# A change to a kernel

A Trainium2 kernel in Tile for eight cores. Each change is traced through the code before it is run; then its result is given, and at the end why.

## The inputs

From the reference program:

~~~python
D_MODEL = 2048
BATCH = 1
SEQ = 256
DEPTH = 1
RWKV_WIDTH = 1024
RWKV_HEAD_DIM = 64
RWKV_HEADS = RWKV_WIDTH // RWKV_HEAD_DIM
DECAY_LORA = 64
ICLR_LORA = 64
GN_EPS = 64e-5
MOBA_WIDTH = 1024
MOBA_HEAD_DIM = 64
MOBA_HEADS = MOBA_WIDTH // MOBA_HEAD_DIM
MOBA_BLOCK = 256
MOBA_TOPK = 3
QUERY_CHUNK = 16
RMS_EPS = 1e-6
NEG_INF = -1e30
IN_SPLITS = (RWKV_WIDTH, RWKV_WIDTH, RWKV_WIDTH, RWKV_WIDTH, DECAY_LORA, ICLR_LORA,
             MOBA_WIDTH, MOBA_WIDTH, MOBA_WIDTH, MOBA_WIDTH, D_MODEL, D_MODEL)
IN_COLS = 4 * RWKV_WIDTH + DECAY_LORA + ICLR_LORA + 4 * MOBA_WIDTH + 2 * D_MODEL
kernel_name = "hybrid_rwkv7_moba_gated_block"
_first_inputs = setup_float32
_narrow_inputs = setup_float32
~~~

The reference program's inputs, by name, type and shape, before any split over the cores:

~~~text
x: bfloat16 [1, 256, 2048]
norm_w: bfloat16 [1, 2048]
w_in: bfloat16 [1, 2048, 12416]
mu_r: bfloat16 [1, 1024]
mu_k: bfloat16 [1, 1024]
mu_v: bfloat16 [1, 1024]
mu_w: bfloat16 [1, 64]
mu_a: bfloat16 [1, 64]
w0: bfloat16 [1, 1024]
w_decay_up: bfloat16 [1, 64, 1024]
a0: bfloat16 [1, 1024]
w_iclr_up: bfloat16 [1, 64, 1024]
k_k: bfloat16 [1, 1024]
k_a: bfloat16 [1, 1024]
r_k: bfloat16 [1, 1024]
gn_w: bfloat16 [1, 1024]
gn_b: bfloat16 [1, 1024]
q_norm_w: bfloat16 [1, 64]
k_norm_w: bfloat16 [1, 64]
w_proj_rwkv: bfloat16 [1, 1024, 2048]
w_proj_moba: bfloat16 [1, 1024, 2048]
w_out: bfloat16 [1, 2048, 2048]
~~~

## The kernel

This version passes the check below. Parts that the changes do not touch are left out, as marked.

~~~python
import contextlib
import numpy as np
import ml_dtypes
import concourse.bass as bass
import concourse.tile as tile
from concourse import mybir
ALL8 = ("core_a", "core_b", "hbm")
BF = mybir.dt.bfloat16
F32 = mybir.dt.float32
I32 = mybir.dt.int32
U16 = mybir.dt.uint16
AL = mybir.AluOpType
AF = mybir.ActivationFunctionType
AX = mybir.AxisListType
T = 256
KT = 16
CDEC = float(np.exp(-0.5))
def input_shard_spec():
    spec = {}
    for n in ("mu_r", "mu_k", "mu_v", "w0", "a0", "k_k", "k_a", "r_k", "gn_w", "gn_b"):
        spec[n] = (None, ALL8)
    for n in ("w_decay_up", "w_iclr_up", "w_proj_rwkv", "w_proj_moba", "w_out"):
        spec[n] = (None, None, ALL8)
    return spec
# ... lines 25 to 44 left out
    return np.concatenate(c, axis=1).astype(ml_dtypes.bfloat16)
def kernel(tc, ins, outs):
    nc = tc.nc
    out = outs[0]
    V, S, G, P = nc.vector, nc.scalar, nc.gpsimd, nc.tensor
# ... lines 50 to 57 left out
    ):
        def st(shape, dt, name):
            return sb.tile(shape, dt, name=name)
        def pmm(shape, name, dt=F32):
            return ps.tile(shape, dt, name=name, tag="mm", bufs=2)
        def pc(shape, name, dt=F32):
            return ps.tile(shape, dt, name=name, tag="c", bufs=2)
        def pt(shape, name, dt=F32):
            return ps.tile(shape, dt, name=name, tag="t", bufs=2)
# ... lines 67 to 77 left out
        ) as cc:
            sem_of = dict(zip([id(t) for t in shared], cc.sems))
            def gather(dst, src, pat):
                sem = sem_of[id(dst)]
                inc = cc.remote_dma_broadcast_einops(dst[:], src[:], remote_sem=sem, repeat=pat)
                cc.wait_inc(sem, inc, acquire=[dst[:]])
# ... lines 84 to 100 left out
            def vrow(eng, n):
                t, i = (rowsB, early.index(n)) if n in early else (rowsC, late.index(n))
                if n in ("q_norm_w", "k_norm_w"):
                    eng.dma_start(out=t[i:i + 1, :].rearrange("p (a b) -> p a b", a=2),
                                  in_=ins[n][0:1, :].unsqueeze(1).broadcast_to([1, 2, 64]))
                elif n == "mu_l":
                    eng.dma_start(out=t[i:i + 1, 0:64], in_=ins["mu_w"][0:1, :])
                    eng.dma_start(out=t[i:i + 1, 64:128], in_=ins["mu_a"][0:1, :])
                else:
                    eng.dma_start(out=t[i:i + 1, :], in_=ins[n][0:1, :])
            def wload(name, base, width, dyn=True, cut=1):
                t = st([128, KT, width], BF, name)
                for i in range(cut):
                    ks = slice(i * KT // cut, (i + 1) * KT // cut)
                    src = win[:, ks, bass.ds(pid * width + base, width)] if dyn else win[:, ks, base:base + width]
                    nc.sync.dma_start(out=t[:, ks], in_=src)
                return t
# ... lines 118 to 141 left out
            for h in range(2):
# ... lines 143 to 146 left out
                for n in (("mu_v",), ("gn_w", "gn_b", "q_norm_w", "k_norm_w"))[h]:
                    vrow(nc.sync, n)
            w_r = wload("w_r", 0, 128)
            w_v = wload("w_v", 2048, 128)
            w_q = wload("w_q", 4224, 128)
            w_kq = wload("w_kq", 5248, 128)
            w_za = wload("w_za", 3072, 128)
# ... lines 154 to 156 left out
            w_m = st([128, 8, 256], BF, "w_m")
            nc.sync.dma_start(out=w_m[:], in_=ins["w_proj_moba"][0].rearrange("(kt p) n -> p kt n", p=128))
            w_r2 = st([128, 8, 256], BF, "w_r2")
            nc.sync.dma_start(out=w_r2[:], in_=ins["w_proj_rwkv"][0].rearrange("(kt p) n -> p kt n", p=128))
            w_o = st([128, KT, 256], BF, "w_o")
            nc.sync.dma_start(out=w_o[:], in_=ins["w_out"][0].rearrange("(kt p) n -> p kt n", p=128))
            xo = st([128, 2, 256], BF, "xo")
            nc.sync.dma_start(out=xo[:], in_=x[:, bass.ds(pid * 256, 256)].rearrange("(tt p) f -> p tt f", p=128))
            nhalf = st([128, 8], F32, "nhalf")
            V.memset(nhalf[:], -0.5)
            PE, DVE, ACT, POOL = (mybir.EngineType.PE, mybir.EngineType.DVE, mybir.EngineType.Activation,
                                  mybir.EngineType.Pool)
# ... lines 169 to 172 left out
            X = ps.tile([128, 3, 2, 64], F32, name="X", tag="X", bufs=1)
# ... lines 174 to 184 left out
            def sumsq(eng, tt, h):
                sl = xs[:, tt, 1024 * h:1024 * h + 1024]
                if eng is S:
                    S.activation(out=sqj[:, 0], in_=sl, func=AF.Square, accum_out=ss[:, tt, h:h + 1])
                else:
                    V.tensor_tensor_reduce(out=sqj[:, 1], in0=sl, in1=sl, scale=1.0, scalar=0.0,
                                           op0=AL.mult, op1=AL.add, accum_out=ss[:, tt, h:h + 1])
            def rsqrt_pool(src, n, scale, eps, name):
                v = st([128, n], F32, f"{name}_v")
                V.tensor_scalar(out=v[:], in0=src, scalar1=scale, scalar2=eps, op0=AL.mult, op1=AL.add)
                r = st([128, n], F32, f"{name}_r")
                G.tensor_tensor(out=r[:], in0=v[:], in1=nhalf[:, 0:n], op=AL.pow)
                return r
            def rsqrt_dve(v, n, name):
                r = st([128, n], F32, f"{name}_r")
                t = st([128, n], F32, f"{name}_t")
                V.tensor_scalar(out=r[:].bitcast(I32), in0=v[:].bitcast(I32), scalar1=-0.5, scalar2=1597463007.0,
                                op0=AL.mult, op1=AL.add)
                for _ in range(2):
                    V.tensor_tensor(out=t[:], in0=r[:], in1=r[:], op=AL.mult)
                    V.scalar_tensor_tensor(out=t[:], in0=t[:], scalar=-0.5, in1=v[:], op0=AL.mult, op1=AL.mult)
                    V.scalar_tensor_tensor(out=r[:], in0=t[:], scalar=1.5, in1=r[:], op0=AL.add, op1=AL.mult)
                return r
            sumsq(V, 0, 0)
            sumsq(S, 1, 0)
            vpsA = pc([128, 16], "vpsA", BF)
            P.transpose(out=vpsA[:], in_=rowsA[:], identity=ident[0:16, 0:16])
            gv = st([128, 16], F32, "gv")
            V.tensor_copy(out=gv[:], in_=vpsA[:])
            hT = [None] * KT
            def pz(shape, name, dt=F32):
                return ps.tile(shape, dt, name=name, tag="Z", bufs=1)
            TPS = (pc, pmm, pt, pt, pc, pz, pc, pt)
            def transposed(q, eng):
                tp = TPS[q]([128, 2, T], f"tp{q}")
                for tt in range(2):
                    for j in range(2):
                        kt = q * 2 + j
                        P.matmul(tp[:, j, tt * 128:(tt + 1) * 128], lhsT=xs[:, tt, kt * 128:(kt + 1) * 128],
                                 rhs=ident[:], start=True, stop=True)
                ht = st([128, 2, T], BF, f"hT{q}")
                if eng is S:
                    for j in range(2):
                        S.activation(out=ht[:, j], in_=tp[:, j], func=AF.Copy,
                                     scale=gv[:, 2 * q + j:2 * q + j + 1])
                else:
                    V.tensor_tensor(out=ht[:], in0=tp[:],
                                    in1=gv[:, 2 * q:2 * q + 2].unsqueeze(2).broadcast_to([128, 2, T]), op=AL.mult)
                hT[2 * q:2 * q + 2] = [ht[:, 0], ht[:, 1]]
            for q in range(4):
                transposed(q, V)
# ... lines 236 to 238 left out
                transposed(q, eng)
            vx = st([128, 2], F32, "vx")
            G.tensor_tensor(out=vx[:], in0=ss[:, :, 0], in1=ss[:, :, 1], op=AL.add)
            G.tensor_scalar(out=vx[:], in0=vx[:], scalar1=1.0 / 2048, scalar2=1e-6, op0=AL.mult, op1=AL.add)
            rstd = st([128, 2], F32, "rstd")
            G.tensor_tensor(out=rstd[:], in0=vx[:], in1=nhalf[:, 0:2], op=AL.pow)
            def proj(w, name, c0=0):
                acc = pmm([128, T], name)
                for kt in range(KT):
                    P.matmul(acc[:], lhsT=w[:, kt, c0:c0 + 128], rhs=hT[kt], start=kt == 0, stop=kt == KT - 1)
                    yield
                return acc
            def proj_tok(w, name):
                acc = pmm([128, 2, 128], name)
                for kt in range(KT):
                    for tt in range(2):
                        P.matmul(acc[:, tt], lhsT=hT[kt][:, tt * 128:(tt + 1) * 128], rhs=w[:, kt],
                                 start=kt + tt == 0, stop=kt == KT - 1, skip_group_check=True)
                    yield
                return acc
            def scaled(acc, name):
                p = st([128, T], F32, f"p_{name}")
                V.tensor_tensor(out=p[:], in0=acc[:], in1=rB[:], op=AL.mult)
                return p
            def shifted(acc, dst, name, omu, mu):
                p = scaled(acc, name)
                V.tensor_scalar(out=dst[:], in0=p[:], scalar1=omu, scalar2=None, op0=AL.mult)
                V.scalar_tensor_tensor(out=dst[:, 1:T], in0=p[:, 0:T - 1], scalar=mu, in1=dst[:, 1:T],
                                       op0=AL.mult, op1=AL.add)
            def advance(gen, n):
                for _ in range(n):
                    next(gen)
            def finished(gen):
                while True:
                    try:
                        next(gen)
                    except StopIteration as e:
                        return e.value
            thb = st([128, 2, T], F32, "th_gb")
            tha = st([128, 2, T], F32, "th_ga")
            def do_gb():
                accs = [pmm([128, T], f"acc_gb{cg}") for cg in range(2)]
                for half in range(2):
                    for cg in range(2):
                        for kt in range(8 * half, 8 * half + 8):
                            P.matmul(accs[cg][:], lhsT=w_gb[:, kt, cg * 128:cg * 128 + 128], rhs=hT[kt],
                                     start=kt == 0, stop=kt == KT - 1)
                            yield
                        if half:
                            p = scaled(accs[cg], f"gb{cg}")
                            S.activation(out=thb[:, cg], in_=p[:], func=AF.Tanh, scale=0.5)
            def do_ga():
                for cg in range(2):
                    p = scaled((yield from proj(w_ga, f"acc_ga{cg}", cg * 128)), f"ga{cg}")
                    S.activation(out=tha[:, cg], in_=p[:], func=AF.Tanh, scale=0.5)
            rS, rk = st([128, T], F32, "rS"), st([128, T], BF, "rk")
            qkw = st([128, 1], F32, "qkw")
            def do_r():
                vecC = columns(columns_pe(rowsC, 1), 1)
                col.update({n: vecC[:, i:i + 1] for i, n in enumerate(late)})
                one_minus("mu_r", "mu_v")
                G.tensor_tensor(out=qkw[:], in0=col["q_norm_w"], in1=col["k_norm_w"], op=AL.mult)
                acc = yield from proj(w_r, "acc_r")
                shifted(acc, rS, "rS", om["mu_r"][:], col["mu_r"])
                V.tensor_tensor(out=RA[:, :, 1], in0=rS[:].rearrange("p (c t) -> p c t", c=2), in1=Ei[:, :, 1:129],
                                op=AL.mult)
                V.scalar_tensor_tensor(out=rk[:], in0=rS[:], scalar=col["r_k"], in1=k2[:], op0=AL.mult, op1=AL.mult)
            vS = st([128, T], BF, "vS")
            def do_v():
                acc = yield from proj(w_v, "acc_v")
                shifted(acc, vS, "vS", om["mu_v"][:], col["mu_v"])
            ms = st([128, 8], F32, "ms")
            raws = []
            def do_tok(i, nm, w):
                acc = yield from proj_tok(w, f"acc_{nm}")
                rw = st([128, 4, 64], F32, f"raw_{nm}")
                S.copy(out=rw[:], in_=acc[:].rearrange("p a (h d) -> p (a h) d", h=2))
                sq_ = st([128, 4, 64], F32, f"sq_{nm}")
                G.tensor_tensor(out=sq_[:], in0=rw[:], in1=rw[:], op=AL.mult)
                V.tensor_reduce(out=ms[:, 4 * i:4 * i + 4], in_=sq_[:], axis=AX.X, op=AL.add)
                raws.append(rw)
            zs, gz = st([128, T], F32, "zs"), st([128, T], F32, "gz")
            def do_za():
                p = scaled((yield from proj(w_za, "acc_za")), "za")
                thz = st([128, T], F32, "thz")
                S.activation(out=thz[:], in_=p[:], func=AF.Tanh, scale=0.5)
                V.scalar_tensor_tensor(out=zs[:], in0=thz[:], scalar=1.0, in1=p[:], op0=AL.add, op1=AL.mult)
                S.activation(out=gz[:], in_=zs[:], func=AF.Copy, scale=col["gn_w"])
            vB = st([128, 2, 128], BF, "vB")
            def do_vq():
                acc = yield from proj_tok(w_vq, "vacc")
                for tt in range(2):
                    S.activation(out=vB[:, tt], in_=acc[:, tt], func=AF.Copy, scale=rstd[:, tt:tt + 1])
            zsb = st([128, T], F32, "zsb")
            def do_zb():
                p = scaled((yield from proj(w_zb, "acc_zb")), "zb")
                thzb = st([128, T], F32, "thzb")
                S.activation(out=thzb[:], in_=p[:], func=AF.Tanh, scale=0.5)
                V.scalar_tensor_tensor(out=zsb[:], in0=thzb[:], scalar=1.0, in1=p[:], op0=AL.add, op1=AL.mult)
            jobs = [("gb", do_gb()), ("r", do_r()), ("v", do_v()), ("q", do_tok(0, "q", w_q)),
                    ("k", do_tok(1, "k", w_kq)), ("za", do_za()), ("vq", do_vq()), ("zb", do_zb()), ("ga", do_ga())]
            def fill(n):
                while n and jobs:
                    try:
                        next(jobs[0][1])
                        n -= 1
                    except StopIteration:
                        jobs.pop(0)
            def need(name):
                while any(nm == name for nm, _ in jobs):
                    finished(jobs.pop(0)[1])
            def idle(n):
                for _ in range(n):
                    P.matmul(X[:].rearrange("p a b c -> p (a b c)"), lhsT=zer[:, 0:128], rhs=zer[:], start=False,
                             stop=False, skip_group_check=True)
            def columns_pe(rows, n):
                vps = (pc, pt)[n]([128, 8], f"vps{n}", BF)
                P.transpose(out=vps[:], in_=rows[:], identity=ident[0:8, 0:8])
                return vps
            def columns(vps, n):
                vec = st([128, 8], F32, f"vec{n}")
                V.tensor_copy(out=vec[:], in_=vps[:])
                return vec
            gl = proj(w_l, "acc_l")
            advance(gl, 9)
            vps0 = columns_pe(rowsB, 0)
            rps = pt([128, T], "rps")
            advance(gl, 3)
            for tt in range(2):
                dg = st([128, 128], F32, f"dg{tt}")
                S.activation(out=dg[:], in_=ident[:], func=AF.Copy, scale=rstd[:, tt:tt + 1])
                P.matmul(rps[:, tt * 128:(tt + 1) * 128], lhsT=ones[:], rhs=dg[:], start=True, stop=True)
            rB = st([128, T], F32, "rB")
            S.copy(out=rB[:], in_=rps[:])
            vec = columns(vps0, 0)
            col = {n: vec[:, i:i + 1] for i, n in enumerate(early)}
            om = {}
            def one_minus(*ns):
                for n in ns:
                    om[n] = st([128, 1], F32, f"om_{n}")
                    G.tensor_scalar(out=om[n][:], in0=col[n], scalar1=-1.0, scalar2=1.0, op0=AL.mult, op1=AL.add)
            one_minus("mu_l")
            hw = st([128, 2], F32, "hw")
            G.tensor_scalar(out=hw[:], in0=vec[:, 0:2], scalar1=0.5, scalar2=None, op0=AL.mult)
            one_minus("mu_k")
            kkh = st([128, 1], F32, "kkh")
            G.tensor_scalar(out=kkh[:], in0=col["k_k"], scalar1=-0.5, scalar2=None, op0=AL.mult)
            ka = st([128, 2], F32, "ka")
            G.tensor_scalar(out=ka[:, 0:1], in0=col["k_a"], scalar1=0.5, scalar2=None, op0=AL.mult)
            G.tensor_scalar(out=ka[:, 1:2], in0=col["k_a"], scalar1=-0.5, scalar2=1.0, op0=AL.mult, op1=AL.add)
            NA0 = [st([128, 2, 2, 64], BF, f"NA0{h}") for h in range(2)]
            for h in range(2):
                G.memset(NA0[h][:], 0.0)
            acc = finished(gl)
            xl = st([128, T], F32, "xl")
            shifted(acc, xl, "xl", om["mu_l"][:], col["mu_l"])
            xwa = st([128, T], BF, "xwa")
            S.activation(out=xwa[0:64], in_=xl[0:64], func=AF.Tanh)
            V.tensor_copy(out=xwa[64:128], in_=xl[64:128])
            gk = proj(w_k, "acc_k")
            advance(gk, 12)
            ups = pc([128, T], "ups")
            P.matmul(ups[:], lhsT=wup[0:64, :], rhs=xwa[0:64, :], start=True, stop=True)
            aps_ = pc([128, T], "aps_")
            P.matmul(aps_[:], lhsT=wup[64:128, :], rhs=xwa[64:128, :], start=True, stop=True)
            acc = finished(gk)
            tu = st([128, T], F32, "tu")
            S.activation(out=tu[:], in_=ups[:], func=AF.Tanh, scale=0.5, bias=hw[:, 0:1])
            ta = st([128, T], F32, "ta")
            S.activation(out=ta[:], in_=aps_[:], func=AF.Tanh, scale=0.5, bias=hw[:, 1:2])
            kf = st([128, T], F32, "kf")
            G.tensor_scalar(out=kf[:], in0=ta[:], scalar1=ka[:, 0:1], scalar2=ka[:, 1:2], op0=AL.mult, op1=AL.add)
            M0 = [[st([128, 3, 128], BF, f"M0{c}{h}") for h in range(2)] for c in range(2)]
            for h in range(2):
                for c in range(2):
                    G.memset(M0[c][h][:], 0.0)
            kS = st([128, T], F32, "kS")
            pk = scaled(acc, "kS")
            V.tensor_tensor_scan(out=cs[:, 1:T + 1], data0=one[:], data1=tu[:], initial=0.0, op0=AL.add, op1=AL.add)
            refs = st([128, 5], F32, "refs")
            V.tensor_scalar(out=refs[:, 0:2], in0=cs[:, 64:193:128], scalar1=CDEC / 2, scalar2=None, op0=AL.mult)
            V.tensor_scalar(out=refs[:, 2:4], in0=cs[:, 64:193:128], scalar1=-CDEC / 2, scalar2=None, op0=AL.mult)
            V.tensor_scalar(out=kS[:], in0=pk[:], scalar1=om["mu_k"][:], scalar2=None, op0=AL.mult)
            V.scalar_tensor_tensor(out=kS[:, 1:T], in0=pk[:, 0:T - 1], scalar=col["mu_k"], in1=kS[:, 1:T],
                                   op0=AL.mult, op1=AL.add)
            Ei = st([128, 2, 129], F32, "Ei")
            En = st([128, 2, 128], F32, "En")
            def e_pos(c):
                S.activation(out=Ei[:, c], in_=cs[:, c * 128:c * 128 + 129], func=AF.Exp, scale=-CDEC / 2,
                             bias=refs[:, c:c + 1])
            def e_neg(c):
                S.activation(out=En[:, c], in_=cs[:, c * 128 + 1:c * 128 + 129], func=AF.Exp, scale=CDEC / 2,
                             bias=refs[:, 2 + c:3 + c])
            e_pos(0)
            e_pos(1)
            ksq = st([128, T], BF, "ksq")
            S.activation(out=ksq[:], in_=kS[:], func=AF.Square, scale=col["k_k"])
            e_neg(0)
            e_neg(1)
            b2 = st([128, T], F32, "b2")
            V.scalar_tensor_tensor(out=b2[:], in0=ta[:], scalar=1.0, in1=kS[:], op0=AL.add, op1=AL.mult)
            kss = pc([128, 2, 2], "kss")
            idle(4)
            fill(5)
            idle(2)
            for c in range(2):
                P.matmul(kss[:, c], lhsT=ksq[:, c * 128:(c + 1) * 128], rhs=ones_b[:, ::64], start=True, stop=True)
            kmx = st([128, 4], F32, "kmx")
            V.tensor_scalar(out=kmx[:], in0=kss[:].rearrange("p a b -> p (a b)"), scalar1=1e-24, scalar2=None,
                            op0=AL.max)
            rec = st([128, 4, 64], BF, "rec")
            V.reciprocal(out=kmx[:], in_=kmx[:])
            V.tensor_copy(out=rec[:], in_=kmx[:].unsqueeze(2).broadcast_to([128, 4, 64]))
            RA = st([128, 2, 2, 128], BF, "RA")
            V.scalar_tensor_tensor(out=RA[:, :, 0], in0=kS[:].rearrange("p (c t) -> p c t", c=2), scalar=col["k_k"],
                                   in1=Ei[:, :, 0:128], op0=AL.mult, op1=AL.mult)
            fill(4)
            rbc = pc([128, 2, 128], "rbc")
            for c in range(2):
                P.matmul(rbc[:, c], lhsT=rec[:, 2 * c:2 * c + 2].rearrange("p a b -> p (a b)"), rhs=ident[:], start=True,
                         stop=True)
            P.matmul(X[:, 2], lhsT=RA[:, 1, 0], rhs=ident[:], start=False, stop=False, skip_group_check=True)
            b3 = st([128, 2, 128], F32, "b3")
            V.scalar_tensor_tensor(out=b3[:], in0=b2[:].rearrange("p (c t) -> p c t", c=2), scalar=kkh[:], in1=rbc[:],
                                   op0=AL.mult, op1=AL.mult)
            Bt = st([128, 2, 128], BF, "Bt")
            V.tensor_tensor(out=Bt[:], in0=b3[:], in1=En[:], op=AL.mult)
            fill(6)
            lo, hi = slice(0, 64), slice(64, 128)
            N21 = st([64, 2, 2, 64], BF, "N21")
            for h in range(2):
                hs = slice(h * 64, h * 64 + 64)
                pN = pt([64, 2, 64], f"pN{h}")
                pA = pc([128, 2, 2, 64], f"pA{h}")
                for c in range(2):
                    for bs in (lo, hi):
                        P.matmul(pA[bs, c, 0], lhsT=RA[hs, c, 0, bs], rhs=Bt[hs, c, bs], start=True, stop=True)
                        P.matmul(pA[bs, c, 1], lhsT=Bt[hs, c, bs], rhs=RA[hs, c, 0, bs], start=True, stop=True)
                    P.matmul(pN[:, c], lhsT=Bt[hs, c, lo], rhs=RA[hs, c, 0, hi], start=True, stop=True)
                V.copy_predicated(out=NA0[h][:], mask=blk64.rearrange("p c (k j) -> p c k j", k=2), data=pA[:])
                S.copy(out=N21[:, h], in_=pN[:])
            Zp = ps.tile([128, 2, 2, 64], F32, name="Zp", tag="Z", bufs=1)
            Z1 = st([128, 2, 2, 64], BF, "Z1")
            for h in range(2):
                V.tensor_tensor(out=Z1[:, h], in0=NA0[h][:, :, 1], in1=eye64.unsqueeze(1).broadcast_to([128, 2, 64]),
                                op=AL.add)
            S.activation(out=refs[:, 4:5], in_=refs[:, 1:2], func=AF.Exp, scale=-1.0, bias=refs[:, 0:1])
            head.close()
            k2 = st([128, T], F32, "k2")
            Kt = st([128, 2, 128], BF, "Kt")
            NA = NA0
            Zs = Z1
            for lev in range(6):
                nx = [None, None]
                if lev < 5:
                    k = 2 if lev < 4 else 1
                    for h in range(2):
                        fill(1)
                        sq = pc([128, 2, 2, 64], f"sq{lev}{h}")
                        nx[h] = lv.tile([128, 2, 2, 64], BF, name=f"NA{lev + 1}_{h}", tag=f"NA{h}")
# ... lines 499 to 504 left out
                        if h:
                            V.tensor_copy(out=nx[h][:, :, 0:k], in_=sq[:, :, 0:k])
                        else:
                            S.copy(out=nx[h][:, :, 0:k], in_=sq[:, :, 0:k])
                if lev == 0:
                    P.matmul(Zp[:], lhsT=ident[:], rhs=Z1[:], start=True, stop=False, skip_group_check=True)
                    V.tensor_tensor(out=k2[:], in0=kf[:], in1=kS[:], op=AL.mult)
                    V.tensor_tensor(out=Kt[:], in0=k2[:].rearrange("p (c t) -> p c t", c=2), in1=En[:], op=AL.mult)
                if lev > 1:
                    Zs = lv.tile([128, 2, 2, 64], BF, name=f"Zs{lev}", tag="Zs")
                    S.copy(out=Zs[:], in_=Zp[:])
                if lev:
                    if lev == 5:
                        fill(4)
                    for h in range(2):
                        for c in range(2):
                            for bs in (lo, hi):
                                P.matmul(Zp[bs, h, c], lhsT=NA[h][bs, c, 0], rhs=Zs[bs, h, c], start=False,
                                         stop=lev == 5, skip_group_check=True)
                NA = nx
            Zf = st([128, 2, 2, 64], BF, "Zf")
            S.copy(out=Zf[:], in_=Zp[:])
            need("r")
            fill(3)
            tkp = pt([128, 2, 128], "tkp", BF)
            P.transpose(out=tkp[:, 0], in_=Bt[:, 0], identity=ident[:])
            P.transpose(out=tkp[:, 1], in_=Kt[:, 0], identity=ident[:])
            tok = st([128, 2, 128], BF, "tok")
            S.copy(out=tok[:], in_=tkp[:])
            fill(9)
            for c in range(2):
                for h in range(2):
                    hs = slice(h * 64, h * 64 + 64)
                    pp = pt([128, 3, 128], f"pp{c}{h}")
                    P.matmul(pp[:, 0:2], lhsT=Kt[hs, c], rhs=RA[hs, c], start=True, stop=True)
                    P.matmul(pp[:, 2], lhsT=Bt[hs, c], rhs=RA[hs, c, 1], start=True, stop=True)
                    V.copy_predicated(out=M0[c][h][:], mask=upper, data=pp[:])
                    fill(4)
            need("v")
            fill(2)
            vcp = pt([128, 2, 128], "vcp")
            for c in range(2):
                P.matmul(vcp[:, c], lhsT=vS[:, c * 128:(c + 1) * 128], rhs=cent, start=True, stop=True)
            Vc = st([128, 2, 128], BF, "Vc")
            S.copy(out=Vc[:], in_=vcp[:])
            Up = ps.tile([128, 3, 2, 64], F32, name="Up", tag="Z", bufs=1)
            P.matmul(Up[:].rearrange("p a b c -> p (a b c)"), lhsT=zer[:, 0:128], rhs=zer[:], start=True, stop=False,
                     skip_group_check=True)
            bps = pt([128, T], "bps")
            P.matmul(bps[:], lhsT=ones_b, rhs=rk[:], start=True, stop=True)
            bon = st([128, T], F32, "bon")
            V.tensor_tensor(out=bon[:], in0=bps[:], in1=vS[:], op=AL.mult)
            fill(3)
            for c in range(2):
                for h in range(2):
# ... lines 560 to 562 left out
            U = st([128, 3, 2, 64], BF, "U")
            def evac(dst, src, bs):
                S.copy(out=dst[bs], in_=src[bs])
            for bs in (lo, hi):
                evac(Gs, X, bs)
                fill(4)
                for h in range(2):
                    P.matmul(Up[bs, 0, h], lhsT=Zf[bs, h, 0], rhs=Gs[bs, 0, h], start=False, stop=True,
# ... lines 571 to 574 left out
                evac(U, Up, bs)
                fill(4)
                if bs is lo:
                    for h in range(2):
# ... lines 579 to 591 left out
            V.scalar_tensor_tensor(out=Sbd[:], in0=spm[:], scalar=refs[:, 4:5], in1=ones_b, op0=AL.mult, op1=AL.mult)
            fill(4)
            P.matmul(Up[:, 1], lhsT=W1T[:], rhs=Sbd[:], start=False, stop=True, skip_group_check=True)
            U1 = st([128, 2, 64], BF, "U1")
            V.tensor_copy(out=U1[:], in_=Up[:, 1])
            Us = [U[:, 0], U1[:]]
            def Ymm(c):
                Y = pc([128, 2, 64], f"Y{c}")
                if c:
                    P.matmul(Y[:], lhsT=RA[:, 1, 1], rhs=Sbd[:], start=True, stop=False, skip_group_check=True)
                for h in range(2):
                    hs = slice(h * 64, h * 64 + 64)
                    P.matmul(Y[:, h], lhsT=M0[c][h][:, 1], rhs=Vc[:, c, hs], start=c == 0, stop=False,
                             skip_group_check=True)
                    P.matmul(Y[:, h], lhsT=M0[c][h][:, 2], rhs=Us[c][:, h], start=False, stop=True,
                             skip_group_check=True)
                ysq = st([128, 64], BF, f"ysq{c}")
                yss = st([128, 2], F32, f"yss{c}")
                for h in range(2):
                    S.activation(out=ysq[:], in_=Y[:, h], func=AF.Square, accum_out=yss[:, h:h + 1])
                yr = rsqrt_pool(yss[:], 2, 1.0 / 64, 64e-5, f"yr{c}")
                yn = st([128, 2, 64], BF, f"yn{c}")
                V.tensor_tensor(out=yn[:], in0=Y[:], in1=yr[:].unsqueeze(2).broadcast_to([128, 2, 64]), op=AL.mult)
                return yn
            yn0 = Ymm(0)
            fill(4)
            yn1 = Ymm(1)
            need("k")
            ev = st([128, 8], F32, "ev")
            V.tensor_scalar(out=ev[:].rearrange("p (i t h) -> p i t h", i=2, t=2),
                            in0=vx[:].unsqueeze(1).unsqueeze(3).broadcast_to([128, 2, 2, 2]), scalar1=1e-6,
                            scalar2=None, op0=AL.mult)
            V.scalar_tensor_tensor(out=ev[:], in0=ms[:], scalar=1.0 / 64, in1=ev[:], op0=AL.mult, op1=AL.add)
            rr = rsqrt_dve(ev, 8, "rr")
            nts = []
            for i, nm in enumerate(("q", "k")):
                nt = st([128, 4, 64], BF, f"nt_{nm}")
                V.tensor_tensor(out=nt[:], in0=raws[i][:],
                                in1=rr[:, 4 * i:4 * i + 4].unsqueeze(2).broadcast_to([128, 4, 64]), op=AL.mult)
                nts.append(nt)
            need("za")
            fill(2)
            bz = st([128, T], F32, "bz")
            V.scalar_tensor_tensor(out=bz[:], in0=bon[:], scalar=col["gn_b"], in1=zs[:], op0=AL.add, op1=AL.mult)
            def ya_out(c, yn):
                ytp = pc([128, 128], f"ytp{c}", BF)
                P.transpose(out=ytp[:], in_=yn[:].rearrange("p a b -> p (a b)"), identity=ident[:])
                cl = slice(c * 128, (c + 1) * 128)
                y1 = st([128, 128], F32, f"y1{c}")
                V.tensor_tensor(out=y1[:], in0=ytp[:], in1=gz[:, cl], op=AL.mult)
                V.tensor_tensor(out=ya_loc[c][:], in0=y1[:], in1=bz[:, cl], op=AL.add)
                gather(ya_all[c], ya_loc[c], "R p f -> S p R f")
            ya_out(0, yn0)
            fill(4)
            ya_out(1, yn1)
            fill(4)
            qk = []
            for nm, nt in zip("qk", nts):
                tp_ = pt([128, 2, 128], f"tp_{nm}", BF)
                for tt in range(2):
                    P.transpose(out=tp_[:, tt], in_=nt[:, 2 * tt:2 * tt + 2].rearrange("p a b -> p (a b)"),
                                identity=ident[:])
                o_ = st([128, T], BF, f"o_{nm}")
                if nm == "q":
                    S.activation(out=o_[:], in_=tp_[:].rearrange("p a b -> p (a b)"), func=AF.Copy, scale=qkw[:])
                else:
                    S.copy(out=o_[:], in_=tp_[:].rearrange("p a b -> p (a b)"))
                qk.append(o_)
            qn, kn = qk
            fill(6)
            pes = []
            for h in range(2):
                hs = slice(h * 64, h * 64 + 64)
                sp = pt([128, 384], f"sp{h}")
                P.matmul(sp[:, 0:128], lhsT=qn[hs, 0:128], rhs=kn[hs, 0:128], start=True, stop=False)
                P.matmul(sp[:, 0:128], lhsT=ident[:], rhs=causal, start=False, stop=True)
# ... lines 668 to 670 left out
                mx = st([128, 2], F32, f"mx{h}")
                V.reduce_max(out=mx[:, 0:1], in_=sp[:, 0:128], axis=AX.X)
                V.reduce_max(out=mx[:, 1:2], in_=sp[:, 128:384], axis=AX.X)
                nm_ = st([128, 2], F32, f"nm{h}")
                V.tensor_scalar(out=nm_[:], in0=mx[:], scalar1=-0.125, scalar2=None, op0=AL.mult)
                pe = st([128, 384], BF, f"pe{h}")
                sm = st([128, 2], F32, f"sm{h}")
                S.activation(out=pe[:, 0:128], in_=sp[:, 0:128], func=AF.Exp, scale=0.125, bias=nm_[:, 0:1],
                             accum_out=sm[:, 0:1])
                S.activation(out=pe[:, 128:384], in_=sp[:, 128:384], func=AF.Exp, scale=0.125, bias=nm_[:, 1:2],
# ... lines 681 to 726 left out
            wrm = ps.tile([128, 256], F32, name="wrm", tag="X", bufs=1)
# ... lines 728 to 742 left out
~~~

## The check

Each version is built for the chip and then run in the instruction-level simulator with its race detector on. The run must end, and the outputs must be finite and agree with the reference within bounds. A version can fail by a data race, a semaphore race, a deadlock, NaN or inf, wrong values, a read of memory that it has not written, or a refusal by the build. The simulator fills memory that was never written with NaN and refuses most reads of bytes that still belong to an earlier tile. Tile gives a tile its slot at its first write; tiles of one tag take their slots in the order in which the code first writes them, while other ready work may be reordered; a deadlock over slots is found when the kernel is built.

## Change 1, to the kernel above

~~~diff
--- before.py
+++ after.py
@@ -195,16 +195,6 @@
                 r = st([128, n], F32, f"{name}_r")
                 G.tensor_tensor(out=r[:], in0=v[:], in1=nhalf[:, 0:n], op=AL.pow)
                 return r
-            def rsqrt_dve(v, n, name):
-                r = st([128, n], F32, f"{name}_r")
-                t = st([128, n], F32, f"{name}_t")
-                V.tensor_scalar(out=r[:].bitcast(I32), in0=v[:].bitcast(I32), scalar1=-0.5, scalar2=1597463007.0,
-                                op0=AL.mult, op1=AL.add)
-                for _ in range(2):
-                    V.tensor_tensor(out=t[:], in0=r[:], in1=r[:], op=AL.mult)
-                    V.scalar_tensor_tensor(out=t[:], in0=t[:], scalar=-0.5, in1=v[:], op0=AL.mult, op1=AL.mult)
-                    V.scalar_tensor_tensor(out=r[:], in0=t[:], scalar=1.5, in1=r[:], op0=AL.add, op1=AL.mult)
-                return r
             sumsq(V, 0, 0)
             sumsq(S, 1, 0)
             vpsA = pc([128, 16], "vpsA", BF)
@@ -242,8 +232,8 @@
             G.tensor_scalar(out=vx[:], in0=vx[:], scalar1=1.0 / 2048, scalar2=1e-6, op0=AL.mult, op1=AL.add)
             rstd = st([128, 2], F32, "rstd")
             G.tensor_tensor(out=rstd[:], in0=vx[:], in1=nhalf[:, 0:2], op=AL.pow)
-            def proj(w, name, c0=0):
-                acc = pmm([128, T], name)
+            def proj(w, name, c0=0, bank=pmm):
+                acc = bank([128, T], name)
                 for kt in range(KT):
                     P.matmul(acc[:], lhsT=w[:, kt, c0:c0 + 128], rhs=hT[kt], start=kt == 0, stop=kt == KT - 1)
                     yield
@@ -276,17 +266,18 @@
                         return e.value
             thb = st([128, 2, T], F32, "th_gb")
             tha = st([128, 2, T], F32, "th_ga")
-            def do_gb():
-                accs = [pmm([128, T], f"acc_gb{cg}") for cg in range(2)]
-                for half in range(2):
-                    for cg in range(2):
-                        for kt in range(8 * half, 8 * half + 8):
-                            P.matmul(accs[cg][:], lhsT=w_gb[:, kt, cg * 128:cg * 128 + 128], rhs=hT[kt],
-                                     start=kt == 0, stop=kt == KT - 1)
-                            yield
-                        if half:
-                            p = scaled(accs[cg], f"gb{cg}")
-                            S.activation(out=thb[:, cg], in_=p[:], func=AF.Tanh, scale=0.5)
+            gb_accs = []
+            def do_gb(half):
+                if not half:
+                    gb_accs.extend(pmm([128, T], f"acc_gb{cg}") for cg in range(2))
+                for cg in range(2):
+                    for kt in range(8 * half, 8 * half + 8):
+                        P.matmul(gb_accs[cg][:], lhsT=w_gb[:, kt, cg * 128:cg * 128 + 128], rhs=hT[kt],
+                                 start=kt == 0, stop=kt == KT - 1)
+                        yield
+                    if half:
+                        p = scaled(gb_accs[cg], f"gb{cg}")
+                        S.activation(out=thb[:, cg], in_=p[:], func=AF.Tanh, scale=0.5)
             def do_ga():
                 for cg in range(2):
                     p = scaled((yield from proj(w_ga, f"acc_ga{cg}", cg * 128)), f"ga{cg}")
@@ -294,18 +285,18 @@
             rS, rk = st([128, T], F32, "rS"), st([128, T], BF, "rk")
             qkw = st([128, 1], F32, "qkw")
             def do_r():
-                vecC = columns(columns_pe(rowsC, 1), 1)
+                vecC = columns(columns_pe(rowsC, 0), 1)
                 col.update({n: vecC[:, i:i + 1] for i, n in enumerate(late)})
                 one_minus("mu_r", "mu_v")
                 G.tensor_tensor(out=qkw[:], in0=col["q_norm_w"], in1=col["k_norm_w"], op=AL.mult)
-                acc = yield from proj(w_r, "acc_r")
+                acc = yield from proj(w_r, "acc_r", bank=pt)
                 shifted(acc, rS, "rS", om["mu_r"][:], col["mu_r"])
                 V.tensor_tensor(out=RA[:, :, 1], in0=rS[:].rearrange("p (c t) -> p c t", c=2), in1=Ei[:, :, 1:129],
                                 op=AL.mult)
                 V.scalar_tensor_tensor(out=rk[:], in0=rS[:], scalar=col["r_k"], in1=k2[:], op0=AL.mult, op1=AL.mult)
             vS = st([128, T], BF, "vS")
             def do_v():
-                acc = yield from proj(w_v, "acc_v")
+                acc = yield from proj(w_v, "acc_v", bank=pt)
                 shifted(acc, vS, "vS", om["mu_v"][:], col["mu_v"])
             ms = st([128, 8], F32, "ms")
             raws = []
@@ -313,9 +304,6 @@
                 acc = yield from proj_tok(w, f"acc_{nm}")
                 rw = st([128, 4, 64], F32, f"raw_{nm}")
                 S.copy(out=rw[:], in_=acc[:].rearrange("p a (h d) -> p (a h) d", h=2))
-                sq_ = st([128, 4, 64], F32, f"sq_{nm}")
-                G.tensor_tensor(out=sq_[:], in0=rw[:], in1=rw[:], op=AL.mult)
-                V.tensor_reduce(out=ms[:, 4 * i:4 * i + 4], in_=sq_[:], axis=AX.X, op=AL.add)
                 raws.append(rw)
             zs, gz = st([128, T], F32, "zs"), st([128, T], F32, "gz")
             def do_za():
@@ -335,7 +323,7 @@
                 thzb = st([128, T], F32, "thzb")
                 S.activation(out=thzb[:], in_=p[:], func=AF.Tanh, scale=0.5)
                 V.scalar_tensor_tensor(out=zsb[:], in0=thzb[:], scalar=1.0, in1=p[:], op0=AL.add, op1=AL.mult)
-            jobs = [("gb", do_gb()), ("r", do_r()), ("v", do_v()), ("q", do_tok(0, "q", w_q)),
+            jobs = [("gb0", do_gb(0)), ("r", do_r()), ("v", do_v()), ("gb1", do_gb(1)), ("q", do_tok(0, "q", w_q)),
                     ("k", do_tok(1, "k", w_kq)), ("za", do_za()), ("vq", do_vq()), ("zb", do_zb()), ("ga", do_ga())]
             def fill(n):
                 while n and jobs:
@@ -360,17 +348,16 @@
                 V.tensor_copy(out=vec[:], in_=vps[:])
                 return vec
             gl = proj(w_l, "acc_l")
-            advance(gl, 9)
-            vps0 = columns_pe(rowsB, 0)
             rps = pt([128, T], "rps")
-            advance(gl, 3)
+            advance(gl, 11)
             for tt in range(2):
                 dg = st([128, 128], F32, f"dg{tt}")
                 S.activation(out=dg[:], in_=ident[:], func=AF.Copy, scale=rstd[:, tt:tt + 1])
                 P.matmul(rps[:, tt * 128:(tt + 1) * 128], lhsT=ones[:], rhs=dg[:], start=True, stop=True)
             rB = st([128, T], F32, "rB")
             S.copy(out=rB[:], in_=rps[:])
-            vec = columns(vps0, 0)
+            advance(gl, 3)
+            vec = columns(columns_pe(rowsB, 0), 0)
             col = {n: vec[:, i:i + 1] for i, n in enumerate(early)}
             om = {}
             def one_minus(*ns):
@@ -395,13 +382,11 @@
             xwa = st([128, T], BF, "xwa")
             S.activation(out=xwa[0:64], in_=xl[0:64], func=AF.Tanh)
             V.tensor_copy(out=xwa[64:128], in_=xl[64:128])
-            gk = proj(w_k, "acc_k")
-            advance(gk, 12)
+            acc = finished(proj(w_k, "acc_k"))
             ups = pc([128, T], "ups")
             P.matmul(ups[:], lhsT=wup[0:64, :], rhs=xwa[0:64, :], start=True, stop=True)
             aps_ = pc([128, T], "aps_")
             P.matmul(aps_[:], lhsT=wup[64:128, :], rhs=xwa[64:128, :], start=True, stop=True)
-            acc = finished(gk)
             tu = st([128, T], F32, "tu")
             S.activation(out=tu[:], in_=ups[:], func=AF.Tanh, scale=0.5, bias=hw[:, 0:1])
             ta = st([128, T], F32, "ta")
@@ -418,7 +403,7 @@
             refs = st([128, 5], F32, "refs")
             V.tensor_scalar(out=refs[:, 0:2], in0=cs[:, 64:193:128], scalar1=CDEC / 2, scalar2=None, op0=AL.mult)
             V.tensor_scalar(out=refs[:, 2:4], in0=cs[:, 64:193:128], scalar1=-CDEC / 2, scalar2=None, op0=AL.mult)
-            V.tensor_scalar(out=kS[:], in0=pk[:], scalar1=om["mu_k"][:], scalar2=None, op0=AL.mult)
+            S.activation(out=kS[:], in_=pk[:], func=AF.Copy, scale=om["mu_k"][:])
             V.scalar_tensor_tensor(out=kS[:, 1:T], in0=pk[:, 0:T - 1], scalar=col["mu_k"], in1=kS[:, 1:T],
                                    op0=AL.mult, op1=AL.add)
             Ei = st([128, 2, 129], F32, "Ei")
@@ -430,16 +415,16 @@
                 S.activation(out=En[:, c], in_=cs[:, c * 128 + 1:c * 128 + 129], func=AF.Exp, scale=CDEC / 2,
                              bias=refs[:, 2 + c:3 + c])
             e_pos(0)
-            e_pos(1)
             ksq = st([128, T], BF, "ksq")
             S.activation(out=ksq[:], in_=kS[:], func=AF.Square, scale=col["k_k"])
+            e_pos(1)
             e_neg(0)
             e_neg(1)
             b2 = st([128, T], F32, "b2")
             V.scalar_tensor_tensor(out=b2[:], in0=ta[:], scalar=1.0, in1=kS[:], op0=AL.add, op1=AL.mult)
             kss = pc([128, 2, 2], "kss")
-            idle(4)
-            fill(5)
+            idle(3)
+            fill(6)
             idle(2)
             for c in range(2):
                 P.matmul(kss[:, c], lhsT=ksq[:, c * 128:(c + 1) * 128], rhs=ones_b[:, ::64], start=True, stop=True)
@@ -450,9 +435,10 @@
             V.reciprocal(out=kmx[:], in_=kmx[:])
             V.tensor_copy(out=rec[:], in_=kmx[:].unsqueeze(2).broadcast_to([128, 4, 64]))
             RA = st([128, 2, 2, 128], BF, "RA")
-            V.scalar_tensor_tensor(out=RA[:, :, 0], in0=kS[:].rearrange("p (c t) -> p c t", c=2), scalar=col["k_k"],
+            G.scalar_tensor_tensor(out=RA[:, :, 0], in0=kS[:].rearrange("p (c t) -> p c t", c=2), scalar=col["k_k"],
                                    in1=Ei[:, :, 0:128], op0=AL.mult, op1=AL.mult)
-            fill(4)
+            idle(3)
+            fill(3)
             rbc = pc([128, 2, 128], "rbc")
             for c in range(2):
                 P.matmul(rbc[:, c], lhsT=rec[:, 2 * c:2 * c + 2].rearrange("p a b -> p (a b)"), rhs=ident[:], start=True,
@@ -463,7 +449,8 @@
                                    op0=AL.mult, op1=AL.mult)
             Bt = st([128, 2, 128], BF, "Bt")
             V.tensor_tensor(out=Bt[:], in0=b3[:], in1=En[:], op=AL.mult)
-            fill(6)
+            idle(2)
+            fill(7)
             lo, hi = slice(0, 64), slice(64, 128)
             N21 = st([64, 2, 2, 64], BF, "N21")
             for h in range(2):
@@ -483,9 +470,11 @@
                 V.tensor_tensor(out=Z1[:, h], in0=NA0[h][:, :, 1], in1=eye64.unsqueeze(1).broadcast_to([128, 2, 64]),
                                 op=AL.add)
             S.activation(out=refs[:, 4:5], in_=refs[:, 1:2], func=AF.Exp, scale=-1.0, bias=refs[:, 0:1])
+            k2 = st([128, T], F32, "k2")
+            V.tensor_tensor(out=k2[:], in0=kf[:], in1=kS[:], op=AL.mult)
+            Kt = st([128, 2, 128], BF, "Kt")
+            V.tensor_tensor(out=Kt[:], in0=k2[:].rearrange("p (c t) -> p c t", c=2), in1=En[:], op=AL.mult)
             head.close()
-            k2 = st([128, T], F32, "k2")
-            Kt = st([128, 2, 128], BF, "Kt")
             NA = NA0
             Zs = Z1
             for lev in range(6):
@@ -508,8 +497,6 @@
                             S.copy(out=nx[h][:, :, 0:k], in_=sq[:, :, 0:k])
                 if lev == 0:
                     P.matmul(Zp[:], lhsT=ident[:], rhs=Z1[:], start=True, stop=False, skip_group_check=True)
-                    V.tensor_tensor(out=k2[:], in0=kf[:], in1=kS[:], op=AL.mult)
-                    V.tensor_tensor(out=Kt[:], in0=k2[:].rearrange("p (c t) -> p c t", c=2), in1=En[:], op=AL.mult)
                 if lev > 1:
                     Zs = lv.tile([128, 2, 2, 64], BF, name=f"Zs{lev}", tag="Zs")
                     S.copy(out=Zs[:], in_=Zp[:])
@@ -525,13 +512,13 @@
             Zf = st([128, 2, 2, 64], BF, "Zf")
             S.copy(out=Zf[:], in_=Zp[:])
             need("r")
-            fill(3)
+            fill(4)
             tkp = pt([128, 2, 128], "tkp", BF)
             P.transpose(out=tkp[:, 0], in_=Bt[:, 0], identity=ident[:])
             P.transpose(out=tkp[:, 1], in_=Kt[:, 0], identity=ident[:])
             tok = st([128, 2, 128], BF, "tok")
             S.copy(out=tok[:], in_=tkp[:])
-            fill(9)
+            fill(8)
             for c in range(2):
                 for h in range(2):
                     hs = slice(h * 64, h * 64 + 64)
@@ -617,12 +604,17 @@
             fill(4)
             yn1 = Ymm(1)
             need("k")
+            for i, rw in enumerate(raws):
+                sq_ = st([128, 4, 64], F32, f"sq_{i}")
+                G.tensor_tensor(out=sq_[:], in0=rw[:], in1=rw[:], op=AL.mult)
+                V.tensor_reduce(out=ms[:, 4 * i:4 * i + 4], in_=sq_[:], axis=AX.X, op=AL.add)
             ev = st([128, 8], F32, "ev")
             V.tensor_scalar(out=ev[:].rearrange("p (i t h) -> p i t h", i=2, t=2),
                             in0=vx[:].unsqueeze(1).unsqueeze(3).broadcast_to([128, 2, 2, 2]), scalar1=1e-6,
                             scalar2=None, op0=AL.mult)
             V.scalar_tensor_tensor(out=ev[:], in0=ms[:], scalar=1.0 / 64, in1=ev[:], op0=AL.mult, op1=AL.add)
-            rr = rsqrt_dve(ev, 8, "rr")
+            rr = st([128, 8], F32, "rr")
+            G.tensor_tensor(out=rr[:], in0=ev[:], in1=nhalf[:], op=AL.pow)
             nts = []
             for i, nm in enumerate(("q", "k")):
                 nt = st([128, 4, 64], BF, f"nt_{nm}")
~~~

### Trace

1. Hunks in order.
 - `rsqrt_dve` is removed.
 - `proj` gains `bank=pmm`.
 - `do_gb` becomes `do_gb(half)` with the shared list `gb_accs` (two "mm" slots).
 - `do_r` puts its column transpose in tag "c" (name `vps0`), and `acc_r` and `acc_v` move to tag "t".
 - The square and reduce leave `do_tok`; jobs become gb0, r, v, gb1, q, k and so on.
 - `rps`, `rB` and `vps0` are reordered around `gl`, and `w_k` is projected in one go.
 - `kS` is first written on ScalarE, and `e_pos(1)` moves after `ksq`.
 - `idle`/`fill` counts change.
 - `RA[:, :, 0]` moves to GpSimd.
 - `k2` and `Kt` are written before `head.close()`.
 - `sq_`/`ms` move after `need("k")`, and `rr` becomes a GpSimd pow.

2. `rsqrt_dve`: the printed caller was `rr = rsqrt_dve(ev, 8, "rr")`, which is replaced. Lines 681 to 726 and 728 to 742 are left out, and no guess is made about them. The new `rr` is `ev` raised to `nhalf[:]`. `nhalf` is [128, 8] of -0.5 from `V.memset(nhalf[:], -0.5)`, and `ev` is [128, 8]. The printed `rsqrt_pool` uses the same op, engine and dtype, and all operands are SBUF. The value is ev^-0.5, more exact than two Newton steps.

3. Fill counts, by hand. gb0 yields 2 x 8 = 16 times. `fill(6)` gives 6, `fill(3)` 9, `fill(7)` 16. The generator is exhausted but not yet popped. The first `fill(1)` at lev 0, h 0 meets StopIteration, pops gb0 and enters `do_r`. Ten `fill(1)` calls give 10 matmuls of r, `fill(4)` at lev 5 gives 14, and `need("r")` runs the last two and the tail. At that tail `RA`, `Ei` and `k2` all exist, `k2` being written before `head.close()`. No name is read before its writer.

4. Tag "mm". After `tp1`, `acc_l` and `acc_k` come next. Both are read by `scaled` before `fill(6)` writes `acc_gb0`. gb0 then holds both slots until gb1 ends. Does anything want "mm" between? r and v now use `bank=pt`, and q is queued behind gb1. gb1 runs kt 8..15 with start False and stop at 15 on the same tiles, so each sum covers kt 0..15 with one start per bank. `extend` consumes its generator at once, so both tiles exist before the first matmul. No cycle here.

5. Tag "t", two slots. Written in order: the `tp` tiles, `rps`, `pN0`, `pN1`, `acc_r`, `acc_v`, `tkp`, `pp00`, `pp01`, `pp10`, `pp11`, `vcp`, `bps`. `rps` is created earlier but first written at its `dg` matmul. `acc_r` takes a slot freed by `S.copy(out=N21[:, h], in_=pN[:])`. After `need("r")`, `fill(4)` writes four matmuls into `acc_v` in the other slot. `tkp` then needs `acc_r` freed, and its only reader, `scaled` in `shifted`, is already in the program.

6. Could `pp00` wait for `acc_v` while `acc_v`'s later matmuls stand behind `pp00` on TensorE? v has 4 + 8 = 12 matmuls at `pp00`. Slots come from a free pool, and `tkp`'s slot is freed by `S.copy(out=tok[:], in_=tkp[:])`. So `pp00` takes that slot, `copy_predicated` frees it, and `fill(4)` brings v to 16. `pp01` takes the same slot again. The next `fill(4)` pops v, runs `shifted` on `acc_v` and gives gb1 4. One slot keeps circulating, so the suspected deadlock would need strict rotation, which the pool does not use. `pp10` and `pp11` leave gb1 at 8 and 12.

7. Tag "c". The first `vps0` is written after 14 steps of `gl` and copied at once. `ups`, `aps_`, `kss`, `rbc`, `pA0` and `pA1` follow, each with readers ahead of the next need. The second `vps0` goes before `sq00`; it needs a `pA` freed by `copy_predicated`, and is itself freed by the copy to `vec1`. The repeated name carries an explicit tag, and loop tiles repeat names ordinarily. `vec1` stays apart from `vec0`, so `early` columns survive.

8. The `gl` reorder: 11 + 3 steps, then `finished(gl)` runs the last two. `rB` is written before any `scaled`. `acc` is rebound to `acc_k` only after `shifted(acc, xl, ...)`. The value passed to `scaled(acc, "kS")` is `acc_k`. Right tile in both places.

9. `S.activation(out=kS[:], in_=pk[:], func=AF.Copy, scale=om["mu_k"][:])` multiplies by a [128, 1] fp32 pointer, which the Trainium skill's ScalarE page allows for scale. VectorE then updates columns 1..255 in place; Tile orders the two by the tracked access. `ksq` follows the update. `e_pos(1)` still precedes the `do_r` read of `Ei[:, :, 1:129]`.

10. `G.scalar_tensor_tensor` into `RA`: inputs `kS`, `Ei`, `col["k_k"]` are SBUF, output bf16 SBUF. The Trainium skill's PSUM page bars GpSimd from PSUM only, and none is touched. Shapes are [128, 2, 128] on all three. Whether GpSimd takes this op is not stated by the skill; this is the least supported operand choice. Its readers, `P.matmul(X[:, 2], lhsT=RA[:, 1, 0], ...)` and the `pA`, `pN` and `pp` matmuls, get semaphores from Tile.

11. `idle` adds `zer` times `zer` with start False into `X`. The new `idle(2)` runs after the first product lands in `X[:, 2]`; adding zero leaves it unchanged. `idle` sets no start flag, so it clears no bits. The initial write of `X` and of `zer` is in left-out lines, and `idle(4)` already followed them.

12. `k2 = kf * kS` and `Kt = k2 * En`: `kf`, `kS` and `En` are written earlier. The two tiles are 1024 + 512 bytes per partition, now live before `head` closes. The total cannot be formed because the pools are left out.

13. By the end of `need("k")`, gb1, q and k have finished in queue order, so `raws` holds q then k. The loop writes columns 0:4 and 4:8 before `ev` reads all 8. `rw` tiles are SBUF, legal for GpSimd. After `need("za")` both orders have completed za, so later jobs start from vq.

14. Weighing: no printed line yields a race, a stale read or a wrong value. The riskiest new access is `acc_v` sharing tag "t" with `tkp` and the `pp` tiles, closed by the `tok` copy freeing the second slot. What remains is GpSimd taking the fused op, not shown to fail. The forecast is a pass.

Verdict before the run: it passes the check (chance of passing: 77 in 100).

### Result

The version was refused by the build.

~~~text
ValueError: I-432: Engine Pool is invalid for TensorScalarPtr instruction. Must be DVE. A scalar_tensor_tensor runs only on the Vector engine (DVE), and the compiler refuses the program. Use nc.vector.scalar_tensor_tensor
~~~

## Trying a fix

Step 10 of the trace left open whether GpSimd takes the fused op that writes `RA[:, :, 0]`. The message answers it: Engine Pool is invalid for TensorScalarPtr, and a scalar_tensor_tensor must run on DVE. That one call returns to the Vector engine.

~~~diff
--- before.py
+++ after.py
@@ -436,5 +436,5 @@
             V.tensor_copy(out=rec[:], in_=kmx[:].unsqueeze(2).broadcast_to([128, 4, 64]))
             RA = st([128, 2, 2, 128], BF, "RA")
-            G.scalar_tensor_tensor(out=RA[:, :, 0], in0=kS[:].rearrange("p (c t) -> p c t", c=2), scalar=col["k_k"],
+            V.scalar_tensor_tensor(out=RA[:, :, 0], in0=kS[:].rearrange("p (c t) -> p c t", c=2), scalar=col["k_k"],
                                    in1=Ei[:, :, 0:128], op0=AL.mult, op1=AL.mult)
             idle(3)
~~~

The call goes back to the engine and the line that the passing version used, and no other printed `G.scalar_tensor_tensor` exists. Operands and order stay the same, so no value changes. The refusal may have hidden a second fault: the tag "t" slots shared by `acc_v`, `tkp` and the `pp` tiles. The slot order was traced as closing; the room cannot be totalled. Chance of passing: 77 in 100.

The patched version passed the check.

The run confirms that the engine of this one call was the whole obstacle in the check; the patched version was not run on a chip. The patch cures the fault, since the refused instruction is gone. It gives up one line of the change, the move of `RA[:, :, 0]` to GpSimd. The slot sharing and the earlier `k2` and `Kt` passed too, though no run tested either alone.

## Why change 1 failed

The deciding rule comes from the message: a `scalar_tensor_tensor` belongs to the Vector engine. It concerns engine and operation, so operands in SBUF with matching shapes do not help. Before the change the line was on `V`, as every other printed `scalar_tensor_tensor` is, and that protected it.

On a chip. The build refuses this version, so no program exists and nothing reaches a chip.

The trace in hindsight. Step 10 stood at the right line and let it go. It checked memory space and shapes, called the call "the least supported operand choice", and still left it open without a finding. Freedom from PSUM was allowed to stand for legality on the engine.

The printed code gave a hint, though no proof: before the change every printed `scalar_tensor_tensor` is on `V`, while the printed compute calls on `G` are `tensor_tensor`, `tensor_scalar` and `memset`. The `pow` for `rr`, which change 1 also gives to Pool in place of Vector work, had a printed precedent in `rsqrt_pool`; this operation had none.

Step 14 then named the `acc_v` and `tkp` sharing as the riskiest access, and left the fused operation among what was not "shown to fail". The patched version keeps that slot sharing, and the earlier placing of `k2` and `Kt`, so neither was a fault for this check.

To carry over. When a change moves an operation from `nc.vector` to `nc.gpsimd`, check that Pool accepts that very operation, besides checking that its operands avoid PSUM; `scalar_tensor_tensor` is accepted on the Vector engine only.
